# A change to a kernel

A Trainium2 kernel in Tile. Each change is traced through the code before it is run; then its result is given, and at the end why.

## The inputs

From the reference program:

~~~python
D_MODEL = 1024
BATCH = 1
SEQ = 512
DEPTH = 1
D_MIX = 2 * D_MODEL
D_CONV = D_MIX // 2
D_LRU = D_MIX - D_CONV
CONV_GROUPS = 8
LRU_HEADS = 8
LRU_HEAD_DIM = D_LRU // LRU_HEADS
CONV_KERNEL = 31
SHORT_CONV = 4
LRU_C = 8.0
D_IN = 3 * D_CONV + 2 * D_LRU
EPS = 1e-6
N_META = 16
GRID_W = 64
Q_BLOCK = 128
ROPE_THETA = 10000.0
MLA_HEADS = 4
Q_LORA = 256
KV_LORA = 128
NOPE_DIM = 128
ROPE_DIM = 64
V_DIM = 128
QK_DIM = NOPE_DIM + ROPE_DIM
GQA_HEADS = 4
GQA_KV_HEADS = 2
GQA_DIM = 128
AXIAL_HALF = GQA_DIM // 2
MLA_WIDTH = MLA_HEADS * V_DIM
GQA_WIDTH = GQA_HEADS * GQA_DIM
MIX_WIDTH = MLA_WIDTH + GQA_WIDTH
IN_SPLITS = (Q_LORA, KV_LORA, ROPE_DIM, GQA_HEADS * GQA_DIM, GQA_KV_HEADS * GQA_DIM, GQA_KV_HEADS * GQA_DIM)
IN_COLS = sum(IN_SPLITS)
IN_OFFSETS = tuple(int(o) for o in np.cumsum(IN_SPLITS)[:-1])
N_EXPERTS = 32
TOP_K = 4
D_FF = D_MODEL
SWIGLU_LIMIT = 7.0
SWIGLU_ALPHA = 1.702
RMS_EPS = 1e-6
LN_EPS = 1e-5
DEEPNORM_ALPHA = (2.0 * DEPTH) ** 0.25
def setup_inputs(seed=0):
    out = dict(first_inputs(seed))
    for name, value in second_inputs(seed + 1).items():
        if name != "x":
            out[name + "_2"] = value
    return out
def setup_inputs(seed=0):
    import zlib
    import numpy as np
    out = dict(_drawn_inputs(seed))
    spreads = {}
    factors = {'dw_b': 4.444,
     'cln_b': 6.888,
     'pw2_b': 3.803,
     'br': 8.0,
     'bi': 4.67,
     'g_q_a_2': 4.67,
     'g_q_gqa_2': 5.606,
     'g_k_gqa_2': 5.089,
     'b_router_2': 3.538,
     'b_gate_up_2': 8.0,
     'b_down_2': 6.41,
     'ln2_b_2': 2.853}
    for name, (base, spread) in spreads.items():
        noise = np.random.default_rng([zlib.crc32(name.encode()), seed]).standard_normal(out[name].shape)
        drawn = base * np.exp(spread * noise) if base else spread * noise
        out[name] = __import__('jax').numpy.asarray(drawn.astype(out[name].dtype))
    for name, factor in factors.items():
        out[name] = (out[name] * factor).astype(out[name].dtype)
    return out
~~~

## The kernel

This version passes the check below. Parts that the changes do not touch are left out, as marked.

~~~python
from contextlib import ExitStack
import numpy as np
import concourse.bass as bass
import concourse.tile as tile
from concourse import mybir
from concourse._compat import with_exitstack
F32 = mybir.dt.float32
F32R = mybir.dt.float32r
BF16 = mybir.dt.bfloat16
I32 = mybir.dt.int32
AF = mybir.ActivationFunctionType
OP = mybir.AluOpType
PSUM = bass.MemoryType.PSUM
DRAM = bass.MemoryType.DRAM
D = 1024
S = 512
NM = 16
# ... lines 18 to 23 left out
LRU_C = 8.0
# ... lines 25 to 58 left out
class Weights:
    def __init__(self, nc, pools, slots):
        self.nc, self.slots = nc, list(slots)
# ... lines 62 to 65 left out
    def issue(self):
# ... lines 67 to 71 left out
        for view, src in loads:
            self.nc.sync.dma_start(out=view(t), in_=src)
# ... lines 74 to 78 left out
        t, s, n, pieces, slot = self.raw.pop(0)
# ... lines 80 to 99 left out
    def ahead(self, n):
        while len(self.part) < n and self.raw:
            self.split()
    def get(self, ahead=1):
        self.ahead(1 + ahead)
        return self.part.pop(0)
@with_exitstack
def block_kernel(ctx, tc, A, out, dbg=None, upto=99):
# ... lines 108 to 113 left out
    const = ctx.enter_context(tc.tile_pool(name="const", bufs=1))
    ps = ctx.enter_context(tc.tile_pool(name="ps", bufs=1, space=PSUM))
    dram = ctx.enter_context(tc.tile_pool(name="dram", bufs=1, space=DRAM))
    wp = ctx.enter_context(tc.tile_pool(name="wp", bufs=3))
    msch = ctx.enter_context(ExitStack())
    msch.enter_context(tc.manual_schedule())
    def psa(name="pa", shape=(128, 512)):
        return ps.tile(list(shape), F32, tag="a", name=name, bufs=4)
# ... lines 122 to 125 left out
        pe.matmul(o, lh, rh, start=first, stop=False)
        pe.matmul(o, lh, rl, start=False, stop=False)
        pe.matmul(o, ll, rh, start=False, stop=last)
    def split(pl, src, shape, tag, bufs=None, hi_engine=None):
        hi = pl.tile(shape, F32R, tag=tag + "h", name=tag + "h", bufs=bufs)
        lo = pl.tile(shape, F32R, tag=tag + "l", name=tag + "l", bufs=bufs)
        split_to(hi, lo, src)
        return hi, lo
    def split_to(hi, lo, src):
        act.copy(out=hi, in_=src)
        dve.tensor_tensor(out=lo, in0=src, in1=hi.bitcast(F32), op=OP.subtract)
    def bcast(v, pl, tag, bufs=None):
        t = pl.tile([128, D], F32, tag=tag, name=tag, bufs=bufs)
        pool.dma_start(out=t, in_=bass.AP(tensor=v.tensor, offset=v.offset, ap=[[0, 128], [1, D]]))
        return t
    RAW, RAWK, RAWX = 2, 3, 3
    W = Weights(nc, wp, [(wp, f"wraw{i}") for i in range(RAW)])
    def flat(t):
        return t
    def k8(t, n=256):
        return t[:, :8 * n].rearrange("p (k n) -> p k n", k=8)
    def kn(k, n):
        return lambda t: t[:, :k * n].rearrange("p (k n) -> p k n", k=k)
    mod_w, w_in, w_out = A["mod_w"][0], A["w_in"][0], A["w_out"][0]
    def add_cols(w, c0, n=256):
        W.add((kn(8, n), w[:, c0:c0 + n].rearrange("(k p) n -> p k n", p=128)), n=8 * n)
    for c in range(8):
        nh = 2 if c == 0 else 1
        W.add(*[(lambda t, q_=q_, a=a, m=8 // nh: k8(t)[:, m * a:m * a + m, 128 * q_:128 * q_ + 128],
                 w_in[1024 // nh * a:1024 // nh * (a + 1), 1024 * q_ + 128 * c:1024 * q_ + 128 * c + 128]
                 .rearrange("(k p) n -> p k n", p=128)) for a in range(nh) for q_ in range(2)], pieces=nh)
    def add_gates(i):
        W.add(*[(lambda t, q_=q_: t[:, 256 * q_:256 * q_ + 256].rearrange("p (h e) -> p h e", h=2),
                 A[w][0, 2 * i:2 * i + 2].rearrange("h p e -> p h e")) for q_, w in enumerate(("wr", "wi"))], split=False)
    for i in range(4):
        add_cols(w_in, 3072 + 256 * i)
        add_cols(w_in, 2048 + 256 * i)
        add_gates(i)
    for i in range(4):
        add_cols(w_in, 4096 + 256 * i)
        W.add((kn(2, 1024), mod_w[256 * i:256 * i + 256, 2048:3072].rearrange("(k p) n -> p k n", p=128)), split=False)
    for i in range(4):
        add_cols(A["pw2_w"][0], 256 * i)
    for i in range(8):
        W.add((kn(2, 1024), w_out[256 * i:256 * i + 256, :].rearrange("(k p) n -> p k n", p=128)))
    w_in2, w_qb, w_kvb, w_o = A["w_in_2"][0], A["w_q_b_2"][0], A["w_kv_b_2"][0], A["w_o_2"][0]
    def cols_of(w, c0, n):
        return w[:, c0:c0 + n].rearrange("(k p) n -> p k n", p=128)
    add_cols(w_in2, 1216)
    W.add((lambda t: k8(t)[:, :, 0:192], cols_of(w_in2, 256, 192)),
          (lambda t: k8(t)[:, :, 192:256], cols_of(w_in2, 384, 64)))
    for c0 in (960, 448, 704, 0):
        add_cols(w_in2, c0)
    qb4 = w_qb.rearrange("(k p) (h n) -> k p h n", p=128, h=4)
    W.add(*[(lambda t, k=k: t[:, 768 * k:768 * k + 512].rearrange("p (h n) -> p h n", h=4), qb4[k][:, :, 0:128])
            for k in range(2)],
          *[(lambda t, k=k: t[:, 768 * k + 512:768 * k + 768].rearrange("p (h n) -> p h n", h=4), qb4[k][:, :, 128:192])
            for k in range(2)], n=1536)
    W.add((kn(1, 1024), w_kvb.rearrange("(k p) n -> p k n", p=128)), n=1024)
    b_gu, b_dn = A["b_gate_up_2"][0], A["b_down_2"][0]
    for hf in range(2):
        for g in (1, 0):
            W.add((kn(4, 512), w_o[512 * g:512 * g + 512, 512 * hf:512 * hf + 512]
                   .rearrange("(k p) n -> p k n", p=128)))
        if hf == 0:
            for src, n in ((b_gu, 2 * D), (b_dn, D)):
                W.add(*[(lambda t, q_=q_, n=n: t[32 * q_:32 * q_ + 32, 0:n], src) for q_ in range(2)], split=False)
    w_gu, w_dn = A["w_gate_up_2"][0], A["w_down_2"][0]
    NI = NE + NXS
    G, DN = [(0, q_) for q_ in range(4)] + [(1, q_) for q_ in range(4)], [(2, q_) for q_ in range(4)]
    def passes(n):
        p = [(n, *u) for u in G + DN[:2]] if n < NI else []
        return p[:2] + ([(n - 1, *u) for u in DN[2:]] if n else []) + p[2:]
    def add_pass(n, of):
        for e, g, q_ in passes(n):
            gu, dn = of(e)
            w = dn if g == 2 else gu[:, 1024 * g:1024 * g + 1024]
            W.add((kn(2, 1024), w[256 * q_:256 * q_ + 256, :].rearrange("(k p) n -> p k n", p=128)))
    for n in range(NE):
        add_pass(n, lambda e: (w_gu[e], w_dn[e]))
    stA, pX, st = ExitStack(), ExitStack(), ExitStack()
    pB = st.enter_context(tc.tile_pool(name="pB", bufs=1))
    px = pX.enter_context(tc.tile_pool(name="px", bufs=1))
    R = px.tile([128, 4, 128], F32, name="R")
    pool.memset(R, 0.0)
    x_in = A["x"][0]
    xt = [px.tile([128, D], F32, name=f"x{i}") for i in range(4)]
    for i in range(4):
        sp.dma_start(out=xt[i], in_=x_in[128 * i:128 * i + 128, :])
    mod_u = []
    for k in range(8):
        t = px.tile([128, 2048], F32, tag="mraw", name="mraw", bufs=6)
        for c in range(0, 2048, 2048 if k < 7 else 512):
            n = 2048 if k < 7 else 512
            sp.dma_start(out=t[:, c:c + n], in_=mod_w[128 * k:128 * k + 128, c:c + n])
        mod_u.append(t)
    Rc = px.tile([8, 128], F32, name="Rc")
    act.dma_start(out=Rc, in_=A["c"][0].rearrange("(r p) -> r p", p=128))
    sq5 = const.tile([128, 5, 128], F32, name="sq5")
    act.dma_start(out=sq5, in_=A["t_sq"])
    ident = sq5[:, 0, :]
    def row_load(i, r0, src):
        pool.dma_start(out=R[r0:r0 + src.shape[0], i, :], in_=src)
    for r0, name in ((0, "norm_g"), (8, "mod_b"), (32, "dw_b"), (40, "cln_g"), (48, "cln_b"), (56, "pw2_b"),
                     (64, "sc_b"), (72, "br"), (80, "bi"), (88, "lam")):
        row_load(0, r0, A[name][0].rearrange("(r p) -> r p", p=128))
    row_load(0, 96, A["sc_w"][0].rearrange("j (r p) -> (j r) p", p=128))
    dw = A["dw_w"][0].rearrange("j (r p) -> (j r) p", p=128)
    row_load(1, 0, dw[0:128])
    row_load(2, 0, dw[128:248])
    W.prefetch()
    eps = const.tile([128, 3], F32, name="eps")
    dve.memset(eps[:, 0:1], EPS)
    dve.memset(eps[:, 1:2], LN_EPS)
    dve.memset(eps[:, 2:3], LN_EPS / ALPHA ** 2)
    ones = const.tile([128, 128], F32, name="ones")
    dve.memset(ones, 1.0)
    nT = px.tile([128, 8, S], F32, name="nT")
    ss = const.tile([128, 64], F32, name="ss")
    for i in range(4):
        junk = px.tile([128, D], F32, tag="junk", name="junk", bufs=2)
        act.activation(out=junk, in_=xt[i], func=AF.Square, accum_out=ss[:, i:i + 1])
    act.activation(out=ss[:, 4:8], in_=ss[:, 0:4], func=AF.Sqrt, scale=1.0 / D, bias=eps[:, 0:1])
    dve.reciprocal(out=ss[:, 8:12], in_=ss[:, 4:8])
    C = const.tile([128, 4, 128], F32, name="C")
    def columns(i):
# ... lines 252 to 264 stand in the diff
    pw2_b, sc_b, br, bi, lam, sc_w = col(56, 8), col(64, 8), col(72, 8), col(80, 8), col(88, 8), col(96, 32)
    g_q_a, g_kv_a, g_q_g, g_k_g = col(8, 2, 3), col(10, 1, 3), col(11, 1, 3), col(12, 1, 3)
    g_o, l1gc, l1bc = col(13, 8, 3), col(21, 8, 3), col(29, 8, 3)
    def dw_col(j, c):
        n = 8 * j + c
        return C[:, 1 + n // 128, n % 128:n % 128 + 1]
    V = const.tile([128, 12, 8], F32, name="V")
    ca, sA, sB, cvec, ncvec = V[:, 0], V[:, 1], V[:, 2], V[:, 3], V[:, 4]
    ptc = psa("ptc")
    pe.transpose(ptc[:, 0:8], Rc, ident[0:8, 0:8])
    act.activation(out=ca, in_=ptc[:, 0:8], func=AF.Silu)
    macc = px.tile([128, 2048], F32, name="macc")
    def mod_add(k, c0, c1):
        if k == 0:
            dve.tensor_scalar(out=macc[:, c0:c1], in0=mod_u[k][:, c0:c1], scalar1=ca[:, 0:1], scalar2=None, op0=OP.mult)
        else:
            dve.scalar_tensor_tensor(out=macc[:, c0:c1], in0=mod_u[k][:, c0:c1], scalar=ca[:, k:k + 1],
                                     in1=macc[:, c0:c1], op0=OP.mult, op1=OP.add)
    for i in range(4):
        act.activation(out=xt[i], in_=xt[i], func=AF.Copy, scale=ss[:, 8 + i:9 + i])
    for k in range(7):
        mod_add(k, 0, 2048)
    for k in range(8):
        pt = psa("ptx")
        for i in range(4):
            pe.transpose(pt[:, 128 * i:128 * i + 128], xt[i][:, 128 * k:128 * k + 128], ident)
        act.copy(out=nT[:, k, :], in_=pt)
    for i in range(3):
# ... lines 293 to 298 stand in the diff
            pe.transpose(pm[:, m // 4, 128 * (m % 4):128 * (m % 4) + 128],
                         macc[:, 1024 * hf + 128 * m:1024 * hf + 128 * m + 128], ident)
        for a in range(2):
# ... lines 302 to 347 stand in the diff
            bg.pop(0)()
    def proj(o, w, m, xs, nk, n):
        (wh, wl) = w
        wv = [t[:, :nk * n].rearrange("p (k n) -> p k n", k=nk) for t in (wh, wl)]
        for k in range(nk):
            mm3(o, [t[:, k, 128 * m:128 * m + 128] for t in wv], [t[:, k, :] for t in xs], k == 0, k == nk - 1)
    acc = pY.tile([128, 8, NK], F32, tag="acc", name="acc")[:, :, 0:S]
    scs = [pA.tile([128, 4, S], F32, tag=t, name=t) for t in ("scsh", "scsl")]
    r8 = pA.tile([128, 8, S], F32, tag="r8", name="r8")
    ylru = pY.tile([128, 8, NK], F32, tag="ylru", name="ylru")[:, :, 0:S]
    spare = [pA.tile([128, 4 * S], F32R, tag=t, name=t) for t in ("spareh", "sparel")]
    def scs_(c):
        return scs[c // 4][:, c % 4, :]
    def ylru_(c):
        return ylru[:, c, :]
    VV = 13
    def vv(name):
        return pA.tile([128, S + 32], F32, tag="vv", name=name, bufs=VV)
    vt = {}
    def conv31(c):
        v, st_ = vt[c], {}
        def start():
            st_["o"] = acc[:, c, :] if c in POOL_CONV else pss("pc")[:, 0, :]
            act.activation(out=st_["o"], in_=v[:, 30:30 + S], func=AF.Identity, scale=dw_col(30, c),
                           bias=dw_b[:, c:c + 1])
        def tap(j):
            if c in POOL_CONV:
                pr_ = spare[1][:, S * (2 + j % 2):S * (3 + j % 2)].bitcast(F32)
                pool.tensor_scalar(out=pr_, in0=v[:, j:j + S], scalar1=dw_col(j, c), scalar2=0.0, op0=OP.mult, op1=OP.add)
                pool.tensor_tensor(out=st_["o"], in0=st_["o"], in1=pr_, op=OP.add)
                return
            dve.scalar_tensor_tensor(out=acc[:, c, :] if j == 29 else st_["o"], in0=v[:, j:j + S], scalar=dw_col(j, c),
                                     in1=st_["o"], op0=OP.mult, op1=OP.add)
        if c in POOL_CONV:
            start()
            for j in range(30):
                tap(j)
        else:
            bg.append(start)
# ... lines 387 to 392 stand in the diff
            for m, o_ in ((0, pcv), (1, pcg)):
                mm3(o_, [t[:, k, 128 * m:128 * m + 128] for t in wv], [t[:, k, :] for t in (hh, hl)], k == 0, k == 7)
        sg = pA.tile([128, S], F32, tag="sg", name="sg", bufs=2)
        act.activation(out=sg, in_=pcg, func=AF.Sigmoid)
        drain(DR_V)
        v = vt[c] = vv("v")
        dve.memset(v[:, 0:30], 0.0)
        dve.tensor_tensor(out=v[:, 30:30 + S], in0=pcv, in1=sg, op=OP.mult)
        conv31(c)
    for c in range(8):
        dump(f"v{c}", vt[c][:, 30:30 + S])
    xs_, xsp, ixs = {}, {}, {}
    lxb = pA.tile([128, 2, S + 4], F32, tag="lx", name="lx")
    def lru_in(p):
        wx = W.get(1)
        for m in range(2):
            c = 2 * p + m
            plx = psa("plx")
            proj(plx, wx, m, (hh, hl), 8, 256)
            lx = lxb[:, m, 0:S + 3]
            dve.memset(lx[:, 0:3], 0.0)
            xs = spare[1][:, S * (c % 2):S * (c % 2 + 1)].bitcast(F32)
            act.copy(out=lx[:, 3:], in_=plx)
            act.activation(out=xs, in_=plx, func=AF.Identity, scale=sc_w[:, 24 + c:25 + c], bias=sc_b[:, c:c + 1])
            drain(DR_LX)
            for j in range(3):
                dve.scalar_tensor_tensor(out=xs, in0=lx[:, j:j + S], scalar=sc_w[:, 8 * j + c:8 * j + c + 1], in1=xs,
                                         op0=OP.mult, op1=OP.add)
            xs_[c] = xs
            xsp[c] = [spare[0][:, S * (2 * (c % 2) + n):S * (2 * (c % 2) + n + 1)] for n in range(2)]
            split_to(*xsp[c], xs)
    gw = []
    def gate_weights():
        t, slot = W.get(0)
        g = pB.tile([128, 2, 512], F32R, tag="hm", name="gw")
        split_to(g[:, 0, :], g[:, 1, :], t[:, 0:512])
        W.release(slot)
        W.ahead(1)
        gw.append((g[:, 0, :], g[:, 1, :]))
    def lru_gates(p):
        wri = gw.pop(0)
        for c in (2 * p, 2 * p + 1):
            pr, pi = psa("pr"), psa("pi")
            mm3(pr, [t[:, 128 * (c % 2):128 * (c % 2) + 128] for t in wri], xsp[c], True, True)
            mm3(pi, [t[:, 256 + 128 * (c % 2):384 + 128 * (c % 2)] for t in wri], xsp[c], True, True)
            ix = ixs[c] = vv("ixs")[:, 0:S]
            act.activation(out=r8[:, c, :], in_=pr, func=AF.Sigmoid, bias=br[:, c:c + 1])
            act.activation(out=ix, in_=pi, func=AF.Sigmoid, bias=bi[:, c:c + 1])
            drain(DR_G)
            dve.tensor_tensor(out=ix, in0=ix, in1=xs_[c], op=OP.mult)
    t2 = {}
    def lru_a(cs):
        for c in cs:
            t2[c] = vv("t2")[:, 0:S]
            act.activation(out=t2[c], in_=r8[:, c, :], func=AF.Tanh, scale=ncvec[:, c:c + 1])
            act.activation(out=r8[:, c, :], in_=r8[:, c, :], func=AF.Exp, scale=cvec[:, c:c + 1])
            sqa = pA.tile([128, S], F32, tag="sg", name="sqa", bufs=2)
            act.activation(out=sqa, in_=r8[:, c, :], func=AF.Square)
            dve.scalar_tensor_tensor(out=t2[c], in0=sqa, scalar=1.0, in1=t2[c], op0=OP.add, op1=OP.mult)
    def lru_b(cs):
        for c in cs:
            act.activation(out=t2[c], in_=t2[c], func=AF.Sqrt)
        for c in cs:
            dve.tensor_tensor(out=ixs[c], in0=ixs[c], in1=t2[c], op=OP.mult)
            dve.tensor_tensor_scan(out=t2[c], data0=r8[:, c, :], data1=ixs[c], initial=0.0, op0=OP.mult, op1=OP.add)
    def lru_y(cs):
        for c in cs:
            dve.tensor_tensor(out=ylru[:, c, :], in0=t2[c], in1=ylru[:, c, :], op=OP.mult)
    def gate_acc(i):
        wg, slot = W.get(0)
        for k in (2 * i, 2 * i + 1):
            wk = wg[:, 1024 * (k % 2):1024 * (k % 2) + 1024]
            if k == 0:
                dve.tensor_scalar(out=gacc, in0=wk, scalar1=ca[:, 0:1], scalar2=None, op0=OP.mult)
            else:
                dve.scalar_tensor_tensor(out=gacc, in0=wk, scalar=ca[:, k:k + 1], in1=gacc, op0=OP.mult, op1=OP.add)
        W.release(slot)
        W.ahead(1)
    def silu_proj(dst, i, mid=None, beside=None):
        w = W.get(1)
# ... lines 473 to 504 left out
    W.ahead(3)
# ... lines 506 to 513 left out
    act.activation(out=cst[:, 1, :], in_=cst[:, 0, :], func=AF.Sqrt, scale=1.0 / D, bias=eps[:, 0:1])
    dve.reciprocal(out=cst[:, 1, :], in_=cst[:, 1, :])
    ncg = V[:, 10]
    dve.tensor_scalar(out=ncg, in0=cln_g, scalar1=-1.0, scalar2=None, op0=OP.mult)
    prs = pss("prs")[:, 0, :]
    def normal(c):
        dve.tensor_tensor(out=acc[:, c, :], in0=acc[:, c, :], in1=prs, op=OP.mult)
        act.activation(out=acc[:, c, :], in_=acc[:, c, :], func=AF.Silu, scale=ncg[:, c:c + 1], bias=cln_b[:, c:c + 1])
    def chs(c):
        split_to(ch[:, c, :], cl[:, c, :], acc[:, c, :])
    def spread(m):
        if m == 0:
            for i in range(4):
                pe.matmul(prs[:, 128 * i:128 * i + 128], cst[:, 1, i:i + 1].to_broadcast([128, 128]), ident,
# ... lines 528 to 531 left out
    ch = pB.tile([128, 8, S], F32R, tag="hh", name="ch")
    cl = pB.tile([128, 8, S], F32R, tag="hl", name="cl")
# ... lines 534 to 541 left out
    def yparts(u):
        ys = []
        for n in (2 * u, 2 * u + 1):
            src = yc[:, n, :] if n < 8 else ylru[:, n - 8, :]
            ys.append([pA.tile([128, S + 32], F32R, tag="vv", name="yb", bufs=VV)[:, 0:S] for _ in range(2)])
            split_to(*ys[-1], src)
# ... lines 548 to 578 left out
    x2 = pB.tile([128, 4, D], F32, tag="hl", name="x2")
    pool.dma_start(out=x2, in_=x_in.rearrange("(i p) d -> p i d", p=128))
    def ln_stats(pl, src, n, dst, e):
        bs = pl.tile([128, 2, 6], F32, tag="bs", name="bs", bufs=2)
        for q_ in range(2):
            dve.bn_stats(out=bs[:n, q_, :], in_=src[:, 512 * q_:512 * q_ + 512])
        mv = pl.tile([128, 2], F32, tag="mv", name="mv", bufs=2)
        dve.bn_aggr(out=mv[:n], in_=bs[:n])
        act.activation(out=dst[:, 0:1], in_=mv[:n, 1:2], func=AF.Sqrt, bias=eps[:n, e:e + 1])
        dve.reciprocal(out=dst[:, 0:1], in_=dst[:, 0:1])
# ... lines 589 to 593 left out
    hm = pB.tile([NM, D], F32, tag="hm", name="hm")
    pool.dma_start(out=hm, in_=A["meta_tokens_2"])
    acc8 = [psa("po0"), psa("po1"), psa("po2"), psa("po3")]
    s2 = [pss("po4"), pss("po5")]
    po = [acc8[0:2], acc8[2:4], s2[0], s2[1]]
    def po_(i, hf):
        return po[i][hf] if i < 2 else po[i][:, hf, :]
# ... lines 601 to 609 left out
    for u in range(5):
# ... lines 611 to 616 left out
        if u == 2:
            ln_stats(pO, hm, NM, ss[0:NM, 16:18], 1)
            dve.tensor_scalar(out=hm, in0=hm, scalar1=ss[0:NM, 16:17], scalar2=ss[0:NM, 17:18], op0=OP.mult, op1=OP.add)
            affine(hm, NM, leg, leb)
    w5, w6, w7, wvg = W.get(3), W.get(2), W.get(1), W.get(0)
    for slot in extra:
        W.parts.remove(slot)
    ys[7] = yparts(7)
    h = pB.tile([128, 4, D], F32, tag="hh", name="h")
    h_d = dram.tile([S, D], F32, name="h_d")
    hT = [pY.tile([128, 8, NK], F32R, tag=t, name=n) for t, n in (("acc", "hTh"), ("ylru", "hTl"))]
    def emb(i):
# ... lines 629 to 636 left out
        act.activation(out=t[:, 1:2], in_=t[:, 0:1], func=AF.Sqrt, scale=1.0 / D, bias=eps[:, 0:1])
# ... lines 638 to 641 left out
        dve.reciprocal(out=t[:, 2:3], in_=t[:, 1:2])
        dve.bn_aggr(out=t[:, 3:5], in_=bs)
        dve.tensor_scalar(out=t[:, 5:6], in0=t[:, 4:5], scalar1=t[:, 2:3], scalar2=t[:, 2:3], op0=OP.mult, op1=OP.mult)
        act.activation(out=t[:, 5:6], in_=t[:, 5:6], func=AF.Sqrt, bias=eps[:, 1:2])
        dve.reciprocal(out=t[:, 5:6], in_=t[:, 5:6])
        dve.tensor_tensor(out=t[:, 6:7], in0=t[:, 5:6], in1=t[:, 2:3], op=OP.mult)
        dve.scalar_tensor_tensor(out=t[:, 7:8], in0=t[:, 3:4], scalar=-1.0, in1=t[:, 6:7], op0=OP.mult, op1=OP.mult)
        act.activation(out=hi_, in_=x_, func=AF.Identity, scale=t[:, 6:7], bias=t[:, 7:8])
# ... lines 650 to 654 left out
    def h_T(i):
        for a in range(2):
            pt = psa("pth")
            for k in range(4):
                pe.transpose(pt[:, 128 * k:128 * k + 128], h[:, i, 512 * a + 128 * k:512 * a + 128 * k + 128], ident)
            split_to(*[t[:, 4 * a:4 * a + 4, 128 * i:128 * i + 128] for t in hT], pt.rearrange("p (k n) -> p k n", k=4))
    def meta_T():
        pt = psa("pthm")
        for k in range(8):
            pe.transpose(pt[:, 16 * k:16 * k + 16], hm[:, 128 * k:128 * k + 128], ident[0:NM, 0:NM])
        split_to(hT[0][:, :, S:], hT[1][:, :, S:], pt[:, 0:128].rearrange("p (k n) -> p k n", k=8))
# ... lines 666 to 677 left out
    scr = pB.tile([128, 8, S], F32, tag="hl", name="scr").rearrange("p a b -> p (a b)")
# ... lines 679 to 735 left out
    def normed(zc, c0):
        o = pss("pbc")
        for i in range(5):
            m = 128 if i < 4 else NM
            f0 = 128 * i
            while f0 < 128 * i + m:
                f1 = min(128 * i + m, HK if f0 < HK else NK)
                q_ = f0 // HK
                pe.matmul(o[:, q_, f0 - HK * q_:f1 - HK * q_],
                          stat[0:m, 1, 8 * i + c0:8 * i + c0 + 1].to_broadcast([m, 128]),
                          ident[0:m, f0 - 128 * i:f1 - 128 * i], start=True, stop=True)
                f0 = f1
        dve.tensor_tensor(out=w2(zc[:, 0:NK]), in0=w2(zc[:, 0:NK]), in1=wide(o), op=OP.mult)
    def stat_rsqrt(c0):
        for lo_, hi_, m in ((0, 4, 128), (4, 5, NM)):
            src, d0, d1 = [t.rearrange("p (i c) -> p i c", c=8)[:, :, c0:c0 + 1] for t in
                           (sums[0:m, 8 * lo_:8 * hi_], stat[0:m, 0, 8 * lo_:8 * hi_], stat[0:m, 1, 8 * lo_:8 * hi_])]
            act.activation(out=d0, in_=src, func=AF.Sqrt, bias=eps[0:m, 0:1])
            dve.reciprocal(out=d1, in_=d0)
    def taken(src, n, gain, scale):
        t = take()
        act.activation(out=shp(t, n), in_=src, func=AF.Copy, scale=gain)
        if scale is None:
            return t
        sq = take()
        act.activation(out=shp(sq, n), in_=src, func=AF.Square, scale=scale)
# ... lines 762 to 839 left out
        live = []
# ... lines 841 to 880 left out
    def scores(hd, i):
# ... lines 882 to 896 left out
        act.activation(out=w2(pp), in_=wide(s_), func=AF.Exp, scale=qst[:, i, sc:sc + 1], bias=mx[:, 1:2],
# ... lines 898 to 901 left out
    def divide():
        pp, mx = late.pop(0)
        dve.reciprocal(out=mx[:, 3:4], in_=mx[:, 2:3])
        pool.tensor_scalar(out=pp, in0=pp, scalar1=mx[:, 3:4], scalar2=0.0, op0=OP.mult, op1=OP.add)
    def probs_T(hd, kt):
        m = 128 if kt < 4 else NM
        pt = psa("ptp")
        for i in range(4):
            pe.transpose(pt[0:m, 128 * i:128 * i + 128], P[hd, i][:, 128 * kt:128 * kt + m], ident)
        hi, lo = PT[kt] = [pPs[0].tile([128, S], F32R, tag=t, name=t, bufs=3)[0:m] for t in ("PTh", "PTl")]
        act.copy(out=hi, in_=pt[0:m])
        return lambda: dve.tensor_tensor(out=lo, in0=pt[0:m], in1=hi.bitcast(F32), op=OP.subtract)
    o2 = pB.tile([128, 2, S], F32, tag="hm", name="o2")
# ... lines 915 to 922 left out
    def weighed(hd):
        g = hd // 4
        if not osp:
            osp.extend(pB.tile([128, 8, S], F32R, tag=t, name=n) for t, n in (("hl", "osh"), ("hh", "osl")))
        act.activation(out=osp[0][:, hd, :], in_=po_[hd], func=AF.Copy, scale=g_o[:, hd:hd + 1])
# ... lines 928 to 930 left out
        act.activation(out=sq, in_=po_[hd], func=AF.Square, scale=512.0 ** -0.5)
# ... lines 932 to 935 left out
    def g_scales():
        act.copy(out=qst[:, :, 0:6], in_=sums[:, QC:QC + 32].rearrange("p (i c) -> p i c", c=8)[:, :, 0:6])
        dve.tensor_tensor(out=qst[:, :, 1:2], in0=qst[:, :, 0:1], in1=qst[:, :, 1:2], op=OP.add)
        act.activation(out=qst[:, :, 1:6], in_=qst[:, :, 1:6], func=AF.Sqrt, bias=eps[:, 0:1])
        dve.reciprocal(out=qst[:, :, 1:6], in_=qst[:, :, 1:6])
# ... lines 941 to 965 left out
    W.ahead(1)
# ... lines 967 to 969 left out
    def g_ahead():
        W.ahead(1)
# ... lines 972 to 974 left out
    scr2 = pB.tile([128, 8, S], F32, tag="hh", name="scr2").rearrange("p a b -> p (a b)")
# ... lines 976 to 982 left out
    for s_, hd in enumerate(heads):
# ... lines 984 to 1002 left out
        if s_ > 5:
            W.ahead(s_ - 5)
# ... lines 1005 to 1007 left out
    def o_scales():
# ... lines 1009 to 1013 left out
        act.activation(out=rst, in_=pso[:, 0:8].rearrange("p (i g) -> p i g", i=4), func=AF.Sqrt, bias=eps[:, 0:1])
        dve.reciprocal(out=rst, in_=rst)
# ... lines 1016 to 1041 left out
        t, slot = W.get(0)
# ... lines 1043 to 1080 left out
    def norm1(i):
        hi_ = hr[:, i, :]
        act.activation(out=hi_, in_=hi_, func=AF.Identity, scale=st1_(i)[:, 0:1], bias=st1_(i)[:, 1:2])
# ... lines 1084 to 1092 left out
    def logits_T(i):
        pt = pss("pth1")
        hT1[i] = pC.tile([128, 8, 128], F32, tag="hT1", name="hT1", bufs=2)
        for a in range(2):
            for k in range(4):
                pe.transpose(pt[:, a, 128 * k:128 * k + 128], hr[:, i, 512 * a + 128 * k:512 * a + 128 * k + 128], ident)
        for a in range(2):
            act.copy(out=hT1[i][:, 4 * a:4 * a + 4, :], in_=pt[:, a, :].rearrange("p (k n) -> p k n", k=4))
# ... lines 1101 to 1120 left out
    for hf in range(2):
# ... lines 1122 to 1124 left out
        for i in range(4):
# ... lines 1126 to 1141 left out
            if hf:
# ... lines 1143 to 1145 left out
                else:
                    W.ahead(1)
            elif i in (1, 2):
                biases(*((bgu, 2 * D), (bdn, D))[i - 1])
                if i == 2:
                    W.ahead(1)
# ... lines 1152 to 1164 left out
    for i in range(4):
        act.activation(out=ex[:, i, :], in_=lg[:, i, 0:NE], func=AF.Exp, bias=nmx[:, i:i + 1])
# ... lines 1167 to 1171 left out
    def gates():
        dve.tensor_tensor(out=gate, in0=ex, in1=sel, op=OP.mult)
        dve.tensor_reduce(out=gs, in_=gate, axis=mybir.AxisListType.X, op=OP.add)
        dve.reciprocal(out=gs, in_=gs)
# ... lines 1176 to 1228 left out
    def transposed(xg, a):
        pt = psa("pxt")
        for k in range(4):
            pe.transpose(pt[:, 128 * k:128 * k + 128], xg[:, 512 * a + 128 * k:512 * a + 128 * k + 128], ident)
        return slice(4 * a, 4 * a + 4), pt.rearrange("p (k n) -> p k n", k=4)
    def swiglu(pg, ac):
# ... lines 1235 to 1237 left out
        act.activation(out=sg, in_=v2[:, :, :, 0], func=AF.Sigmoid, scale=1.702)
# ... lines 1239 to 1245 left out
    def act_T(ac, c):
        pt = psa("pat")
        for j in range(2):
            pe.transpose(pt[:, 128 * j:128 * j + 128], ac[:, 256 * c + 128 * j:256 * c + 128 * j + 128], ident)
        return slice(2 * c, 2 * c + 2), pt[:, 0:256].rearrange("p (k n) -> p k n", k=2)
    def into(parts, k, src):
        split_to(*[t[:, k, :] for t in parts], src)
# ... lines 1253 to 1325 left out
    def xpose(n):
        it = its[n]
        it["pt"] = [transposed(it["xg"], a) for a in range(2)]
    def xparts(n):
        it = its[n]
        it["xp"] = xT_[n] if n < 2 else [pM.tile([128, 8, 128], F32R, tag=t, name=t, bufs=2) for t in ("xTh", "xTl")]
        for pt in it["pt"]:
            into(it["xp"], *pt)
# ... lines 1334 to 1337 left out
            it["at"] = [pM.tile([128, 8, 128], F32R, tag=t, name=t) for t in ("ath", "atl")]
# ... lines 1339 to 1344 left out
    def finish(n):
        it = its.pop(n)
        y = pM.tile([128, D], F32, tag="y", name="y")
        act.activation(out=y.rearrange("p (a n) -> p a n", a=2), in_=it["acc"][2], func=AF.Copy, scale=it["gt"])
# ... lines 1349 to 1357 left out
    before = {0: [], 1: [(at_parts, -1, 2), (at_parts, -1, 3)], 2: [(place, 2)], 4: [(finish, -1), (gather, 2)],
              5: [(xparts, 1)], 6: [(glu, 0, 0)], 9: [(at_parts, 0, 0), (at_parts, 0, 1)], 10: [(glu, 0, 1)]}
# ... lines 1360 to 1373 left out
    W.ahead(2)
# ... lines 1375 to 1377 left out
    for n in range(NI + 1):
# ... lines 1379 to 1393 left out
        for p, (e, g, q_) in zip(where, passes(n)):
# ... lines 1395 to 1397 left out
            if q_ == 0:
                bias = bgu[:, 1024 * g:1024 * g + 1024] if g < 2 else bdn
                acc = pss("pg")
                it.setdefault("acc", {})[g] = acc
                for c in range(2):
                    pe.matmul(acc[:, c, :], it["se"], bias[:, 512 * c:512 * c + 512], start=True, stop=False)
            acc, src = it["acc"][g], it["xp"] if g < 2 else it["at"]
            for k in range(2):
                sh, sl_ = [t[:, 2 * q_ + k, :] for t in src]
# ... lines 1407 to 1412 left out
            W.ahead(AHEAD)
# ... lines 1414 to 1418 left out
    with tc.For_i(NXS, total, 1) as it:
        with tc.manual_schedule():
# ... lines 1421 to 1443 left out
            for g, (w, bias, src) in enumerate(((gu[:, 0:D], bguf[:, 0:D], xT), (gu[:, D:], bguf[:, D:], xT),
                                                (dn, bdnf, aT))):
                p_ = pss("pg")
                for c in range(2):
                    pe.matmul(p_[:, c, :], se, bias[:, 512 * c:512 * c + 512], start=True, stop=False)
                for q_ in range(4):
# ... lines 1450 to 1453 left out
                    for k in range(2):
                        for c in range(2):
                            pe.matmul(p_[:, c, :], src[:, 2 * q_ + k, :], t[:, k, 512 * c:512 * c + 512],
# ... lines 1457 to 1462 left out
                else:
                    act.activation(out=y.rearrange("p (a n) -> p a n", a=2), in_=p_, func=AF.Copy, scale=gt)
# ... lines 1465 to 1475 left out
    for i in range(4):
# ... lines 1477 to 1482 left out
        act.activation(out=rstd, in_=mv[:, 1:2], func=AF.Sqrt, bias=eps[:, 2:3])
        dve.reciprocal(out=rstd, in_=rstd)
        if i in POOL_LN:
            dve.scalar_tensor_tensor(out=nb, in0=mean, scalar=-1.0, in1=rstd, op0=OP.mult, op1=OP.mult)
            act.activation(out=hx[i], in_=hx[i], func=AF.Identity, scale=rstd, bias=nb)
# ... lines 1488 to 1502 left out
_INS = ["x", "c", "norm_g", "mod_w", "mod_b", "w_in", "dw_w", "dw_b", "cln_g", "cln_b", "pw2_w", "pw2_b", "sc_w",
        "sc_b", "wr", "br", "wi", "bi", "lam", "w_out", "final_g", "meta_tokens_2", "ln_emb_g_2", "ln_emb_b_2",
# ... lines 1505 to 1508 left out
def kernel(**inputs):
# ... lines 1510 to 1513 left out
    for name, a in [(n, inputs[n]) for n in _INS] + list(_tables().items()):
        a = np.ascontiguousarray(a)
        arrays[name] = a
        args[name] = nc.dram_tensor(name, a.shape, mybir.dt.from_np(a.dtype), kind="ExternalInput").ap()
# ... lines 1518 to 1523 left out
~~~

## The check

Each version is built for the chip and then run in the instruction-level simulator with its race detector on. The run must end, and the outputs must be finite and agree with the reference within bounds. A version can fail by a data race, a semaphore race, a deadlock, NaN or inf, wrong values, a read of memory that it has not written, or a refusal by the build. The simulator fills memory that was never written with NaN and refuses most reads of bytes that still belong to an earlier tile. Tile gives a tile its slot at its first write; tiles of one tag take their slots in the order in which the code first writes them, while other ready work may be reordered; a deadlock over slots is found when the kernel is built.

## Change 1, to the kernel above

~~~diff
--- before.py
+++ after.py
@@ -252,13 +252,12 @@
         pt = psa("ptr")
         pe.transpose(pt[:, 0:128], R[:, i, :], ident)
         act.copy(out=C[:, i, :], in_=pt[:, 0:128])
-    def columns_3():
+    def rows_3():
         row_load(3, 8, A["g_q_a_2"][0].rearrange("(r p) -> r p", p=128))
         for r0, name in ((10, "g_kv_a_2"), (11, "g_q_gqa_2"), (12, "g_k_gqa_2")):
             row_load(3, r0, A[name])
         for r0, name in ((13, "g_o_mla_2"), (17, "g_o_gqa_2"), (21, "ln1_g_2"), (29, "ln1_b_2")):
             row_load(3, r0, A[name][0].rearrange("(r p) -> r p", p=128))
-        columns(3)
     def col(c0, n=1, t=0):
         return C[:, t, c0:c0 + n]
     norm_g, mod_b, dw_b, cln_g, cln_b = col(0, 8), col(8, 24), col(32, 8), col(40, 8), col(48, 8)
@@ -293,6 +292,7 @@
         columns(i)
     for q_ in range(4):
         mod_add(7, 512 * q_, 512 * q_ + 512)
+    W.ahead(1)
     for hf in range(2):
         pm = pss("pm")
         for m in range(8):
@@ -302,46 +302,47 @@
             dst = (sB, sA)[hf][:, 4 * a:4 * a + 4]
             dve.tensor_reduce(out=dst, in_=pm[:, a, :].rearrange("p (m n) -> p m n", m=4), axis=mybir.AxisListType.X,
                               op=OP.add)
-    W.ahead(1)
     dve.tensor_tensor(out=sA, in0=sA, in1=mod_b[:, 8:16], op=OP.add)
     dve.scalar_tensor_tensor(out=sA, in0=sA, scalar=1.0, in1=norm_g, op0=OP.add, op1=OP.mult)
     dve.tensor_tensor(out=sB, in0=sB, in1=mod_b[:, 0:8], op=OP.add)
     hh = pB.tile([128, 8, S], F32R, tag="hh", name="hh")
     hl = pB.tile([128, 8, S], F32R, tag="hl", name="hl")
-    for k in range(8):
-        if k in (2, 6):
-            act.activation(out=nT[:, k, :], in_=nT[:, k, :], func=AF.Identity, scale=sA[:, k:k + 1], bias=sB[:, k:k + 1])
-        else:
-            (pool if k % 2 else dve).tensor_scalar(out=nT[:, k, :], in0=nT[:, k, :], scalar1=sA[:, k:k + 1],
-                                                   scalar2=sB[:, k:k + 1], op0=OP.mult, op1=OP.add)
+    def modulated(k):
+        (pool if k % 2 else dve).tensor_scalar(out=nT[:, k, :], in0=nT[:, k, :], scalar1=sA[:, k:k + 1],
+                                               scalar2=sB[:, k:k + 1], op0=OP.mult, op1=OP.add)
+    for k in range(3):
+        modulated(k)
     for k in range(8):
         split_to(hh[:, k, :], hl[:, k, :], nT[:, k, :])
         if k == 1:
             W.rest.pop(0)()
-    columns_3()
+        if k < 5:
+            modulated(k + 3)
+    rows_3()
     for k in range(8):
         dump(f"hT{k}", nT[:, k, :])
     pX.close()
     stY = ExitStack()
     pY = stY.enter_context(tc.tile_pool(name="pY", bufs=1, side="right"))
     pA = stA.enter_context(tc.tile_pool(name="pA", bufs=1))
-    z, t_, q, po, tm = V[:, 5], V[:, 6], V[:, 7], V[:, 8], V[:, 9]
-    dve.tensor_scalar(out=tm, in0=lam, scalar1=-1.0, scalar2=None, op0=OP.mult)
-    dve.tensor_tensor(out=z, in0=lam, in1=tm, op=OP.min)
-    act.activation(out=z, in_=z, func=AF.Exp)
-    dve.tensor_scalar(out=po, in0=z, scalar1=2.0, scalar2=None, op0=OP.add)
-    dve.reciprocal(out=po, in_=po)
-    dve.tensor_tensor(out=t_, in0=z, in1=po, op=OP.mult)
-    dve.tensor_tensor(out=q, in0=t_, in1=t_, op=OP.mult)
-    dve.tensor_scalar(out=po, in0=q, scalar1=1.0 / 17, scalar2=1.0 / 15, op0=OP.mult, op1=OP.add)
-    for n in (13, 11, 9, 7, 5, 3, 1):
-        dve.tensor_tensor(out=po, in0=po, in1=q, op=OP.mult)
-        dve.tensor_scalar(out=po, in0=po, scalar1=1.0 / n, scalar2=None, op0=OP.add)
-    dve.tensor_tensor(out=po, in0=po, in1=t_, op=OP.mult)
-    dve.tensor_scalar(out=tm, in0=tm, scalar1=0.0, scalar2=None, op0=OP.max)
-    dve.scalar_tensor_tensor(out=tm, in0=po, scalar=2.0, in1=tm, op0=OP.mult, op1=OP.add)
-    dve.tensor_scalar(out=cvec, in0=tm, scalar1=-LRU_C, scalar2=None, op0=OP.mult)
-    dve.tensor_scalar(out=ncvec, in0=tm, scalar1=LRU_C, scalar2=None, op0=OP.mult)
+    def lru_rates():
+        z, t_, q, po, tm = V[:, 5], V[:, 6], V[:, 7], V[:, 8], V[:, 9]
+        dve.tensor_scalar(out=tm, in0=lam, scalar1=-1.0, scalar2=None, op0=OP.mult)
+        dve.tensor_tensor(out=z, in0=lam, in1=tm, op=OP.min)
+        act.activation(out=z, in_=z, func=AF.Exp)
+        dve.tensor_scalar(out=po, in0=z, scalar1=2.0, scalar2=None, op0=OP.add)
+        dve.reciprocal(out=po, in_=po)
+        dve.tensor_tensor(out=t_, in0=z, in1=po, op=OP.mult)
+        dve.tensor_tensor(out=q, in0=t_, in1=t_, op=OP.mult)
+        dve.tensor_scalar(out=po, in0=q, scalar1=1.0 / 17, scalar2=1.0 / 15, op0=OP.mult, op1=OP.add)
+        for n in (13, 11, 9, 7, 5, 3, 1):
+            dve.tensor_tensor(out=po, in0=po, in1=q, op=OP.mult)
+            dve.tensor_scalar(out=po, in0=po, scalar1=1.0 / n, scalar2=None, op0=OP.add)
+        dve.tensor_tensor(out=po, in0=po, in1=t_, op=OP.mult)
+        dve.tensor_scalar(out=tm, in0=tm, scalar1=0.0, scalar2=None, op0=OP.max)
+        dve.scalar_tensor_tensor(out=tm, in0=po, scalar=2.0, in1=tm, op0=OP.mult, op1=OP.add)
+        dve.tensor_scalar(out=cvec, in0=tm, scalar1=-LRU_C, scalar2=None, op0=OP.mult)
+        dve.tensor_scalar(out=ncvec, in0=tm, scalar1=LRU_C, scalar2=None, op0=OP.mult)
     bg = []
     def drain(n):
         for _ in range(min(n, len(bg))):
@@ -387,6 +388,10 @@
             bg.extend((lambda j=j: tap(j)) for j in range(30))
     for c in range(8):
         w = W.get(1)
+        if c == 1:
+            lru_rates()
+        if c == 4:
+            columns(3)
         pcv, pcg = psa("pcv"), psa("pcg")
         wv = [k8(t) for t in w]
         for k in range(8):
~~~

### Trace

1. The hunks, in the diff's order.
   - `columns_3` becomes `rows_3`. It keeps the eight `row_load(3, ...)` DMAs into `R[:, 3, :]` and loses `columns(3)`, which is a PE transpose of `R[:, 3, :]` into a PSUM tile of tag "a" and an ACT copy into `C[:, 3, :]`.
   - `W.ahead(1)` moves from after the `pm` reductions to before the `pm` transposes. It touches the weight slots and split parts.
   - The modulation of `nT` becomes `modulated(k)`. k = 2 and 6 go from ACT to DVE, and the calls are interleaved with the splits into `hh` and `hl`.
   - `rows_3()` takes the place of `columns_3()`, before `pX.close()`.
   - The decay-rate block on `V[:, 5..9]`, `cvec` and `ncvec` becomes `lru_rates()`.
   - In the `c` loop, `lru_rates()` runs at c == 1 and `columns(3)` at c == 4.

2. `W.ahead(1)` earlier. `ahead` splits while `len(self.part) < 1` and raw entries exist, so the number of splits is unchanged. The DVE and ACT work in it reads weights and writes parts, not `macc` or `pm`. The `pm` transposes read `macc`, completed by `mod_add(7, ...)`, which is still issued earlier. The body of `split` is partly left out. Its inputs come from `W.prefetch()`, issued well before. Nothing printed depends on the old position.

3. Modulation, by hand. Before the loop, k = 0 runs on DVE, 1 on Pool, 2 on DVE. Then trip 0 splits k = 0 and modulates 3 (Pool). Trip 1 splits k = 1, runs `W.rest.pop(0)()` and modulates 4 (DVE). Trip 4 splits k = 4 and modulates 7 (Pool). Trips 5 to 7 only split. Does a split ever precede its modulation? Split k needs `modulated(k)`: k = 3 is called in trip 0, k = 7 in trip 4. Each of 0..7 is modulated exactly once, 3 + 5 = 8.

4. Are these operands legal? `tensor_scalar` on Pool or DVE takes `nT` in SBUF and `[128, 1]` columns of `sA` and `sB` in `V`, also SBUF. No PSUM operand appears, so Pool's lack of PSUM access is not touched. k = 2 and 6 compute `nT * sA + sB` as the ACT Identity form did. Rounding may differ slightly, far below any sensible bound.

5. `lru_rates()`. Which values does it need? `lam` is `C[:, 0, ...]`, written by `columns(0)` in the `range(3)` loop, before. `C` and `V` are in `const`, which stays open. `cvec` and `ncvec` are first read in `lru_a`, defined after the `c` loop as printed, so the c == 1 call comes first. The names `z, t_, q, po, tm` are now local. Among printed lines, `po` is reassigned before its later use, and `q_` is a different name. The Exp on ACT reads `z` after the DVE `min`; Tile orders that pair through the tile. This hunk closes.

6. `columns(3)`, PSUM side. At c == 4 it takes one tile of tag "a" (`bufs=4`), then `pcv` and `pcg` take two more. The transpose tile is freed by `act.copy(out=C[:, 3, :], ...)`, which follows on ACT. The tiles from c = 2 and c = 3 are the four before it, and those are read by ACT Sigmoid and DVE multiply of their own trips, already issued. PSUM alone forms no cycle.

7. `columns(3)`, the result side. Readers of `C[:, 3]` are `g_q_a`, `g_kv_a`, `g_q_g`, `g_k_g`, `g_o`, `l1gc`, `l1bc`. These are access patterns formed by `col(..., 3)`; the instructions using them belong to the second block, after the `c` loop. A late write is early enough.

8. `columns(3)`, the source side. It reads `R[:, 3, :]`. Where does `R` live? `R = px.tile([128, 4, 128], F32, name="R")`, in `px`, opened on `pX`. The new order is `rows_3()`, then `pX.close()`, then `pY` and `pA` opened, then the `c` loop, with `columns(3)` at c == 4. The read now follows the close of its own pool. Before, `columns_3()` did load and transpose together ahead of `pX.close()`. Is any copy of `R` made elsewhere under that name? None is printed; the closure keeps the px tile.

9. What occupies the space after the close? `pA = stA.enter_context(tc.tile_pool(name="pA", bufs=1))` opens on the side where `px` stood, with `pB` below it. `pA` is large: `scs` takes 2 × 8192 bytes, `r8` 16384, `spare` 2 × 8192, and `vv` 13 × 544 × 4 = 28288 bytes per partition. `R` takes 4 × 128 × 4 = 2048 bytes near the start of `px`, the first tile written there. The space of `pA` therefore covers that of `R`. Exact addresses are not printed.

10. What orders the two? A tile's release depends on all its accessors, and the transpose at c == 4 is now one of them. Storage of `pA` over `px` must then wait for that transpose. Trip 0 writes `sg` with an ACT Sigmoid and `v` with DVE, both in `pA`. Trips 0 and 1 fill the four slots of tag "a": 2 + 2. Trips 2 and 3 need these four slots again, and that of trip 0's `pcv` is freed only after `dve.tensor_tensor(out=v[:, 30:30 + S], in0=pcv, in1=sg, ...)`. That write needs `pA` storage. PE cannot pass the trip 2 matmuls to reach the transpose of trip 4, because `msch.enter_context(tc.manual_schedule())` keeps PE in the written order.

11. The cycle is then: transpose of `R` behind the matmuls of trips 2 and 3; those behind the evacuations of trips 0 and 1; those behind the storage of `pA`; that behind the release of `R`; that behind the transpose. If the release is instead fixed at the close, the transpose reads bytes already handed to `pA`, which is a stale read or a refusal. Neither reading leaves the access sound.

12. The remaining place is `rows_3()` DMAs against the close: they write `R` while it is live, and the release waits for them. That part holds.

13. Weighing. Modulation order, rates and weight lookahead all close. The single fault is the read of `R` after `pX.close()`, met on every schedule. With releases depending on all accessors, the expected first symptom is a slot deadlock found when the kernel is built. A read of released bytes is the next most likely form. The forecast is a deadlock.

Verdict before the run: it deadlocks (chance of passing: 6 in 100).

### Result

The version deadlocked.

~~~text
DeadlockException: Deadlock detected!
Tile wraw_433 (needed by I-434, InstDMACopy from kernel.py::73) is waiting for a slot of tag 'wraw0' of pool 'wp' (bufs=1); all of that tag's slots are held by wraw_265.
If the tiles on a line above must be live at the same time, raise bufs= for their tag or give some of them another tag.
  line 1525, in kernel: with tile.TileContext(nc) as tc:
~~~

## Trying a fix

Steps 8, 10 and 11 found it: `columns(3)` keeps `R` unreleased while trip 0 needs `pA` storage. The split reading `wraw_265` likely queues behind that, so `I-434` cannot fill `wraw_433` in `wraw0`. `C[:, 3, :]` outlives `px`, needs no new space, and can hold the rows.

~~~diff
--- before.py
+++ after.py
@@ -226,5 +226,5 @@
     ident = sq5[:, 0, :]
     def row_load(i, r0, src):
-        pool.dma_start(out=R[r0:r0 + src.shape[0], i, :], in_=src)
+        pool.dma_start(out=(C if i == 3 else R)[r0:r0 + src.shape[0], i, :], in_=src)
     for r0, name in ((0, "norm_g"), (8, "mod_b"), (32, "dw_b"), (40, "cln_g"), (48, "cln_b"), (56, "pw2_b"),
                      (64, "sc_b"), (72, "br"), (80, "bi"), (88, "lam")):
@@ -251,7 +251,8 @@
     def columns(i):
         pt = psa("ptr")
-        pe.transpose(pt[:, 0:128], R[:, i, :], ident)
+        pe.transpose(pt[:, 0:128], (C if i == 3 else R)[:, i, :], ident)
         act.copy(out=C[:, i, :], in_=pt[:, 0:128])
     def rows_3():
+        pool.memset(C[:, 3, :], 0.0)
         row_load(3, 8, A["g_q_a_2"][0].rearrange("(r p) -> r p", p=128))
         for r0, name in ((10, "g_kv_a_2"), (11, "g_q_gqa_2"), (12, "g_k_gqa_2")):
~~~

No printed access to `R` now follows `pX.close()`, so `pA` waits only for earlier work. The memset fills the rows that the eight DMAs leave out. The transpose into PSUM finishes before the copy overwrites `C[:, 3, :]`, and readers of its columns come later. No bytes are added. The remaining risk is an unprinted early reader, or a second slot cycle hidden by the first; both look small. Chance of passing: 88 in 100.

The patched version passed the check.

The pass confirms that taking the late transpose's source out of `px` cures the fault; the patched version was not run on a chip. It keeps every part of the change and gives up only that the eight row loads now follow one more Pool memset. How the stall reaches the weight slot is a guess at the left-out split body, marked likely in the try, and no run tested it.

## Why change 1 failed

The deciding rule is Tile's: a tile's release depends on all its accessors, so one late reader holds back whatever the next pools write in that space, even after the tile's own pool is closed. Before the change, `columns_3()` loaded and transposed the rows ahead of `pX.close()`, so every access to `R` was issued before the first write to a `pA` tile.

On a chip. The build stops while the instructions are being ordered, so no program exists and nothing reaches a chip.

The trace in hindsight. The forecast was right, by the right cause. Steps 8 to 11 decided it: the late read, the four slots of tag "a" and the PE order hold by the printed code.

The overlap of `pA` with `R` in step 9 rested on unprinted addresses; the pass after only the home of these rows changed supports it. Step 11 left two outcomes open; the deadlock settles that the build did not end in a read of released bytes. The trace did not foresee that the message would name a weight slot rather than a tile of `pA` or of tag "a". The patched version keeps the moved `W.ahead(1)`, the modulation and `lru_rates()`, and passes with them in place.

To carry over. When a read is deferred past the close of its tile's pool, list what the next pools write in that space and whether the deferred instruction queues behind work needing those writes. A deadlock message may name a distant slot, so look for what keeps its holder from being released.
